# A change to a kernel

A Trainium2 kernel in raw Bass. Each change is traced through the code before it is run; then its result is given, and at the end why.

## The inputs

From the reference program:

~~~python
D_MODEL = 1024
BATCH = 1
SEQ = 512
DEPTH = 2
N_EVEN = (DEPTH + 1) // 2
N_ODD = DEPTH // 2
ALPHA = (2 * DEPTH) ** 0.25
BETA = (8 * DEPTH) ** -0.25
LN_EPS = 1e-5
MLSTM_HEADS = 4
RET_HEADS = 4
HEAD_DIM = D_MODEL // 8
MLSTM_W = MLSTM_HEADS * HEAD_DIM
RET_W = RET_HEADS * HEAD_DIM
CHUNK = 128
CONV_WIDTH = 4
IN0_SPLITS = (MLSTM_W, 2 * MLSTM_W, 3 * MLSTM_W, 4 * MLSTM_W,
              4 * MLSTM_W + MLSTM_HEADS, 4 * MLSTM_W + 2 * MLSTM_HEADS,
              4 * MLSTM_W + 2 * MLSTM_HEADS + RET_W,
              4 * MLSTM_W + 2 * MLSTM_HEADS + 2 * RET_W,
              4 * MLSTM_W + 2 * MLSTM_HEADS + 3 * RET_W)
IN0_COLS = 4 * MLSTM_W + 2 * MLSTM_HEADS + 4 * RET_W
DIL_HEADS = 8
DIL_DH = D_MODEL // 16
DIL_W = DIL_HEADS * DIL_DH
DIL_CONFIGS = ((128, 1), (512, 4), (2048, 16))
IN1_COLS = len(DIL_CONFIGS) * 3 * DIL_W
N_EXPERTS = 32
N_GROUPS = 4
EXPERTS_PER_GROUP = N_EXPERTS // N_GROUPS
TOP_K = 2
D_EXPERT = D_MODEL // 4
MOE_BLOCK = 128
def setup_inputs(seed: int = 0) -> dict:
    key = jax.random.key(seed)
    ks = jax.random.split(key, 18)
    f32 = jnp.float32
    def nrm(k, shape, scale):
        return jax.random.normal(k, shape, f32) * scale
    return {
        "x": nrm(ks[0], (BATCH, SEQ, D_MODEL), 1.0),
        "w_in_even": nrm(ks[1], (N_EVEN, D_MODEL, IN0_COLS), D_MODEL ** -0.5),
        "i_bias": nrm(ks[2], (N_EVEN, MLSTM_HEADS), 0.1),
        "f_bias": jnp.linspace(3.0, 6.0, MLSTM_HEADS)[None] + nrm(ks[3], (N_EVEN, MLSTM_HEADS), 0.1),
        "conv_w": nrm(ks[4], (N_EVEN, CONV_WIDTH, 2 * MLSTM_W), CONV_WIDTH ** -0.5),
        "conv_b": nrm(ks[5], (N_EVEN, 2 * MLSTM_W), 0.02),
        "mlstm_norm_g": 1.0 + nrm(ks[6], (N_EVEN, MLSTM_W), 0.02),
        "ret_norm_g": 1.0 + nrm(ks[7], (N_EVEN, RET_W), 0.02),
        "w_out_even": nrm(ks[8], (N_EVEN, MLSTM_W + RET_W, D_MODEL), (MLSTM_W + RET_W) ** -0.5 * BETA),
        "w_in_odd": nrm(ks[9], (N_ODD, D_MODEL, IN1_COLS), D_MODEL ** -0.5),
        "w_out_odd": nrm(ks[10], (N_ODD, DIL_W, D_MODEL), DIL_W ** -0.5 * BETA),
        "router_w": nrm(ks[11], (D_MODEL, N_EXPERTS), D_MODEL ** -0.5),
        "router_bias": nrm(ks[12], (N_EXPERTS,), 0.01),
        "w_gate": nrm(ks[13], (DEPTH, N_EXPERTS, D_MODEL, D_EXPERT), D_MODEL ** -0.5),
        "w_up": nrm(ks[14], (DEPTH, N_EXPERTS, D_MODEL, D_EXPERT), D_MODEL ** -0.5),
        "w_down": nrm(ks[15], (DEPTH, N_EXPERTS, D_EXPERT, D_MODEL), D_EXPERT ** -0.5 * BETA),
        "ln_g": 1.0 + nrm(ks[16], (DEPTH, 2, D_MODEL), 0.02),
        "ln_b": nrm(ks[17], (DEPTH, 2, D_MODEL), 0.02),
    }
def setup_inputs(seed=0):
    import zlib
    import numpy as np
    out = dict(_drawn_inputs(seed))
    spreads = {}
    factors = {'i_bias': 200.0, 'conv_b': 3.12, 'ret_norm_g': 3.468}
    for name, (base, spread) in spreads.items():
        noise = np.random.default_rng([zlib.crc32(name.encode()), seed]).standard_normal(out[name].shape)
        drawn = base * np.exp(spread * noise) if base else spread * noise
        out[name] = __import__('jax').numpy.asarray(drawn.astype(out[name].dtype))
    for name, factor in factors.items():
        out[name] = (out[name] * factor).astype(out[name].dtype)
    return out
~~~

## The kernel

This version passes the check below. Parts that the changes do not touch are left out, as marked.

~~~python
import concourse.bass as bass
from concourse import mybir
from contextlib import ExitStack, contextmanager
class Count:
    def __init__(self, eng, name="count"):
        self.eng, self.reg = eng, eng.alloc_register(name)
    def wait(self, sem, value, met):
        self.eng.reg_mov(self.reg, value)
        value = self.eng.snap(self.reg)
        self.eng.wait_ge(met, 1)
        self.eng.wait_ge(sem, value)
class Order:
# ... lines 13 to 30 left out
def trunk(nc, x, w_in_even, i_bias, f_bias, conv_w, conv_b, mlstm_norm_g, ret_norm_g, w_out_even,
# ... lines 32 to 36 left out
    P = 128
    T, D = x.shape[1], x.shape[2]
    NT, KT = T // P, D // P
    HD = D // 8
    NH = 4
    VW = HD + 1
    DH = D // 16
# ... lines 44 to 56 left out
    C = 512
# ... lines 58 to 64 left out
    with ctx:
        KB = 1024
        BASE = 20 * KB
        class Zone:
            def __init__(self, start, size):
                self.at, self.end = start, start + size
            def take(self, name, shape, dt):
                n = 1
                for s in shape[1:]:
                    n *= s
                n *= 2 if dt == bf16 else 4
                t = nc.alloc_sbuf_tensor_at(name, shape, dt, offset=self.at)
                self.at += (n + 31) // 32 * 32
                assert self.at <= self.end, name
                return t
        spare = Zone(4 * KB, 12 * KB)
        lnab = spare.take("lnab", [P, 2, D], f32)
        xs = spare.take("xs", [P, D], f32)
        router_z = Zone(12 * KB, 4 * KB)
# ... lines 84 to 86 left out
        low = Zone(BASE - 4 * KB, KB)
# ... lines 88 to 93 left out
        const = Zone(BASE, 18 * KB)
        ident = const.take("ident", [P, P], f32)
# ... lines 96 to 98 left out
        before = const.take("before", [P, P], bf16)
# ... lines 100 to 112 left out
        rwg1 = Zone(const.at + KB, KB).take("rwg1", [P, KT, E], f32)
        router_z = Zone(const.at, KB)
# ... lines 115 to 118 left out
        cwr = Zone(const.at, 4 * KB).take("cwr", [5, D], f32)
        lngb_z = Zone(const.at, 8 * KB)
# ... lines 121 to 123 left out
        lngb_z = Zone(const.at, 8 * KB)
        sc = [[lngb_z.take(f"sc{i}{b}", [P, T], f32) for b in range(2)] for i in range(2)]
        lngb_z = Zone(const.at, 8 * KB)
        dd1 = lngb_z.take("dd1", [P, 1280], f32)
        mbd = lngb_z.take("mbd", [P, NT, P], f32)
        wdx = Zone(const.at, 8 * KB).take("wdx", [P, 2, D], f32)
        lngb = const.take("lngb", [P, 2, D], f32)
# ... lines 131 to 137 left out
        h = Zone(BASE + 18 * KB, 16 * KB).take("h", [P, NT, D], f32)
        wgx = Zone(BASE + 18 * KB, 16 * KB).take("wgx", [P, 2, KT, F], f32)
        z = Zone(BASE + 18 * KB, 16 * KB)
# ... lines 141 to 143 left out
        z = Zone(XZ, 32 * KB)
# ... lines 145 to 147 left out
        z = Zone(R, 48 * KB)
        raw = [z.take(f"raw{i}", [P, 4, C], f32) for i in range(2)]
        wh = [z.take(f"wh{i}", [P, 4, C], f32r) for i in range(2)]
        wl = [z.take(f"wl{i}", [P, 4, C], f32r) for i in range(2)]
        z = Zone(R + 48 * KB, 90 * KB)
        zy = Zone(z.at, 32 * KB)
        ymt_hi = zy.take("ymt_hi", [P, NH, T], f32r)
        ymt_lo = zy.take("ymt_lo", [P, NH, T], f32r)
        yrt_hi = zy.take("yrt_hi", [P, NH, T], f32r)
        yrt_lo = zy.take("yrt_lo", [P, NH, T], f32r)
        qk = z.take("qk", [P, 2, 2, NH, T], f32)
        v = z.take("v", [P, 2, NT, NH, VW], f32)
        pads = Zone(z.at, 8 * KB)
        wif_hl = pads.take("wif_hl", [P, KT, P], f32r)
        glo = pads.take("glo", [64, T], f32)
        og = z.take("og", [P, 2, NT, NH * HD], f32)
        mb = z.take("mb", [P, NH, T], f32)
        rows = z.take("rows", [64, T], f32)
        mrow = z.take("mrow", [4, T], f32)
        zf = z.take("zf", [4, T], f32)
        ex = z.take("ex", [4, T], f32)
        gn = z.take("gn", [P, 2, NH * HD], f32)
        hm = z.take("hm", [P, NT, HD], f32)
        mvr = z.take("mvr", [P, 4 * NT, 2], f32)
        z = Zone(R + 48 * KB, 90 * KB)
        yo_hi, yo_lo = (Zone(z.at + i * 8 * KB, 8 * KB).take(s, [P, NT, T], f32r)
                        for i, s in enumerate(("yo_hi", "yo_lo")))
        early_z = Zone(z.at, 16 * KB)
        early = [early_z.take(f"early{i}", [P, 4, C], f32) for i in range(2)]
        qg0 = z.take("qg0", [P, NT, T], f32)
        kg0 = z.take("kg0", [P, NT, T], f32)
        pts = [[], []]
        pts[1].append(Zone(z.at, 8 * KB).take("pts10", [P, NT * T], f32))
        q12 = z.take("q12", [P, NT, 2, T], f32)
        pts[1].append(Zone(z.at, 8 * KB).take("pts11", [P, NT * T], f32))
        xt_t = Zone(z.at, 16 * KB).take("xt_t", [P, KT, T], f32)
        k12 = z.take("k12", [P, NT, 2, T], f32)
        tail_z = Zone(z.at, 6 * KB)
        place = tail_z.take("place", [P, T], f32)
        place1 = tail_z.take("place1", [P, T], f32)
        twice = tail_z.take("twice", [P, T], f32)
        pz = Zone(z.at, 16 * KB)
        near_t = pz.take("near_t", [P, 448], f32)
        jdiff = pz.take("jdiff", [P, 224], i32)
        quarter = pz.take("quarter", [P, 224], i32)
        rest = pz.take("rest", [P, 224], f32)
        jfloat = pz.take("jfloat", [P, 224], f32)
        pts[0] = [z.take(f"pts0{b}", [P, NT * T], f32) for b in range(2)]
        v3 = z.take("v3", [P, 3, NT, 8 * DH], f32)
        near1 = z.take("near1", [P, 2, 224], f32)
        wgu, wd = [], []
        for i, at in enumerate((34, 82, 130)):
            z = Zone(BASE + at * KB, 48 * KB)
            wgu.append(z.take(f"wgu{i}", [P, 2, 2, KT, F], f32))
            wd.append(z.take(f"wd{i}", [P, 2, 2, D], f32))
        z = Zone(BASE + 130 * KB, 32 * KB)
        y2 = [z.take(f"y2{i}", [P, 2 * D], f32) for i in range(NT)]
        A = BASE + 178 * KB
        ht = Zone(A, 16 * KB).take("ht", [P, KT, T], f32)
        z = Zone(A, 16 * KB)
        xg = [z.take(f"xg{i}", [P, D], f32) for i in range(3)]
        xgt = z.take("xgt", [P, KT, P], f32)
        z = Zone(A + 16 * KB, 8 * KB)
        yt = [z.take(f"yt{i}", [P, D], f32) for i in range(2)]
        cmp = Zone(A + 16 * KB, 3 * KB).take("cmp", [1, NOVER, E], f32)
        z = Zone(A + 16 * KB, 8 * KB)
        sel = z.take("sel", [P, NT, E], f32)
        msel = z.take("msel", [P, NT, E], f32)
        m8g = z.take("m8g", [P, NT, 4, 8], f32)
# ... lines 217 to 232 left out
        z = Zone(A + 24 * KB, 2 * KB)
# ... lines 234 to 249 left out
        z = Zone(20480 - 3 * KB, 3 * KB)
# ... lines 251 to 253 left out
        z = Zone(20480 - 3 * KB, 3 * KB)
# ... lines 255 to 258 left out
        z = Zone(20480 - 3 * KB, 3 * KB)
# ... lines 260 to 262 left out
        bank = [ctx.enter_context(nc.psum_tensor(f"bank{i}", [P, 512], f32)) for i in range(8)]
        m_dram = nc.dram_tensor("m_dram", [NH, T], f32).ap()
        y_rows = [nc.dram_tensor(f"y_rows{i}", [2 * T, D], f32).ap() for i in range(2)]
        h_rows = [nc.dram_tensor(f"h_rows{i}", [T, D], f32).ap() for i in range(2)]
# ... lines 267 to 270 left out
        ALL_LATE = 10 * 16
        small_ps, rw_steps = sem("taps_gates_columns_sums_in_psum"), sem("router_weights_summed_centred")
        SUMMED, CENTRED = 1, 2
        TAPS, GATES, COLUMNS, SUMS = 1, 2, 3, 4
        tile_out, stat_ready, n_ready = (sem(s) for s in ("out_tiles_done", "ln_stats_ready", "normed_ready"))
        rt_a, h_added = sem("router_xt_ready"), sem("h_tiles_added")
        early_consts, gate_dve, gate_act = (sem(s) for s in
            ("identity_and_gate_zeros_ready", "gate_steps_dve", "gate_steps_act"))
        IDENT, ZEROED = 1, 2
        READ, NEG_ABS, ROWS, UC = 1, 2, 3, 4
        W_HI, SOFTPLUS, EXP_NEG_M = 1, 2, 3
        ln_in = sem("ln_in")
        consts = sem("consts_ready")
        xt_ps, xt_h, xt_l = sem("xt_in_psum"), sem("xt_hi_ready"), sem("xt_lo_ready")
        raw_in = [sem("raw_in0"), sem("raw_in1")]
        raw_first, first_hi, first_lo = sem("raw_first_half_in"), sem("w_first_half_hi"), sem("w_first_half_lo")
        w_hi, w_lo = sem("w_hi_ready"), sem("w_lo_ready")
        unit_done = sem("unit_done")
        act_o, dve_o, pool_o = sem("act_order"), sem("dve_order"), sem("pool_order")
        gate_lo = sem("gate_w_lo")
        silu_done = sem("qk_silu_done")
        bank_done = sem("even_bank_done")
        kept = [sem(f"even_bank_kept{i}") for i in range(4)]
        m_rows = sem("m_rows_stored_and_broadcast")
        M_STORED, M_BROADCAST = 16, 32
        s_ready, d_ready, pt_ready, o_ready = (sem(s) for s in
            ("scores_ready", "decay_ready", "weights_ready", "heads_out_ready"))
        mbd_ready, o_read, y_done = (sem(s) for s in
            ("masked_m_ready", "heads_out_read", "y_done"))
        ln_out = [sem("ln_out_even_tiles"), sem("ln_out_odd_tiles")]
# ... lines 301 to 306 stand in the diff
        rows_out, xg_clear = sem("h_rows_stored"), sem("xg_cleared")
        xgt_first = sem("first_xgt_parts")
        xg_in = [[sem(f"rows_gathered{l}{i}") for i in range(3)] for l in range(2)]
        rt_ps, lg_ps, lt_ready, raw_ps, z_ready, aff_ready = (sem(s) for s in
            ("router_xt_in_psum", "logit_parts_in_psum", "logit_parts_ready", "raw_logits_in_psum", "logits_ready",
             "affinities_ready"))
        oh_ready, cnt_ps, blk_ready, ab_ready, tb_ps, tb_ready = (sem(s) for s in
            ("onehots_ready", "counts_in_psum", "blocks_ready", "table_terms_ready",
             "tables_in_psum", "tables_ready"))
        wgu_in = [[[sem(f"gate_up_half_in{l}{i}{v}") for v in range(2)] for i in range(3)] for l in range(2)]
        gu_half = [sem(f"gate_up_first_half_done{l}") for l in range(2)]
        wd_in = [[sem(f"down_in{l}{i}") for i in range(3)] for l in range(2)]
        wdx_in, wgx_in, moe_done = (sem(s) for s in ("extra_down_in", "extra_gate_up_in", "moe_done"))
        xs_scaled, xs_ready = ([sem(f"{s}{l}") for l in range(2)] for s in
            ("residual_rows_scaled", "residual_rows_ready"))
        y_out = [[sem(f"rows_scattered{l}{i}") for i in range(2)] for l in range(2)]
        (xg_tr, xgt_a, xgt_d, gu_done, sg_ready, hh_ready, ht_tr, ht_sb, dn_done, ya_ready,
         yd_ready, idx_ready) = (
            [sem(f"{s}{l}") for l in range(2)] for s in
            ("rows_turned", "xgt_ready_act", "xgt_ready_dve", "gate_up_done", "silu_ready",
             "hidden_ready", "hidden_transposed", "hidden_t_ready", "down_done", "y_ready_act",
             "y_ready_dve", "pool_indices"))
        y2_in = [sem(f"y2_in{t}") for t in range(NT)]
        near_ready = sem("distances_ready")
        s2_ready, nm_ready, p_ready = (sem(s) for s in ("odd_scores", "odd_neg_max", "odd_weights"))
        t_ready, pta, ptd, o2_ready = (sem(s) for s in
            ("odd_weights_t", "odd_wt_act", "odd_wt_dve", "odd_heads_out"))
        pn_ready, yh, yl = sem("odd_weights_divided"), sem("odd_y_hi"), sem("odd_y_lo")
        out_stored = sem("out_stored")
# ... lines 336 to 363 left out
        CHUNK_COL = (0, C, 3 * C, 2 * C, IN_QR, IN_QR + C, IN_QR + 2 * C, IN_QR + 3 * C)
        block = ctx.enter_context(nc.Block())
        @block.sync
        def _(sp):
            for t in range(NT):
                sp.dma_start(h[:, t, :], x[0, t * P:(t + 1) * P, :]).then_inc(x_in[t], 16)
            for i in range(2):
                part = xe[2 * i * P:2 * (i + 1) * P, 0:C].rearrange("(k p) c -> p k c", p=P)
# ... lines 372 to 376 left out
            def load_ln(n):
                if n == 1 or n == 3:
                    sp.wait_ge(dn_done[n // 2], 4)
                if n == 2:
                    sp.wait_ge(ln_in, 2 * 32)
                    sp.wait_ge(place_ready, 1)
                for i, w in enumerate((ln_g, ln_b)):
                    sp.dma_start((lngb if n % 2 else lnab)[:, i, :], w[n // 2, n % 2:n % 2 + 1, :].to_broadcast([P, D]))\
                      .then_inc(ln_in, 16)
# ... lines 386 to 417 left out
                if q is not None:
                    sp.wait_ge(dn_done[l], q - 2)
                load_down(l, s, experts)
            def odd_unit(m):
                (g, o), dst = ODD[m // 2], raw_of(U_ODD + m, m % 2)
                w = xo.rearrange("(p k) c -> p k c", k=KT)[:, 4 * (m % 2):4 * (m % 2) + 4, :]
                if o is None:
                    sp.dma_start(dst[:, :, :], w[:, :, 2 * C:3 * C]).then_inc(raw_in[m % 2], 16)
                    return
                src = w.rearrange("p k (g s o c) -> p k g s o c", g=3, s=3, o=2)
                for i in range(2):
                    part = src[:, :, i + 1, 2, o, :] if g is None else src[:, :, g, i, o, :]
                    sp.dma_start(dst[:, :, 256 * i:256 * (i + 1)], part).then_inc(raw_in[m % 2], 16)
            def expert_weights(l):
                refill(l, 0, (7,), 3, at=1)
                for q in range(4, NFIX):
                    refill(l, q % 3, (2 * q, 2 * q + 1), q)
                sp.wait_ge(blk_ready, l + 1)
                iters = sp.value_load(ni[0:1, 0:1], min_val=1, max_val=3)
                with sp.Fori(0, iters) as it:
                    for j in range(TRIP):
                        e = [sp.value_load(be[0:1, ds(2 * TRIP * it + (2 * j + b), 1)], min_val=0, max_val=E - 1)
                             for b in range(2)]
                        load_pair(l, (NFIX + j) % 3, e, TRIP * it + (NFIX + j))
                e = [sp.value_load(be[0:1, ds(2 * TRIP * iters + b, 1)], min_val=0, max_val=E - 1) for b in range(2)]
                load_pair(l, NFIX % 3, e, TRIP * iters + NFIX)
                return iters
            def load_y(l):
                sp.wait_ge(moe_done, l + 1)
# ... lines 447 to 453 stand in the diff
                    sp.wait_ge(consts, 1)
                sp.dma_start(y_rows[l][at:at + 2 * P, :].rearrange("(p c) d -> p c d", c=2),
                             lnab[:, 0:1, :].to_broadcast([P, 2, D])).then_inc(y_zero, 16)
            for u in range(1, 2 * 8):
                load_unit(u, u % 2, xe, u % 2 * 4 * P, slice(CHUNK_COL[u // 2], CHUNK_COL[u // 2] + C))
                if 4 <= u < 12:
                    zero_rows(u - 4)
            sp.wait_ge(y_zero, 8 * 16)
            load_ln(0)
            for u in range(4):
                half, c = u // 2, u % 2
                if u == 3:
                    sp.wait_ge(o_ready, 8)
                    for t in range(NT):
                        sp.dma_start(h[:, t, :], x[0, t * P:(t + 1) * P, :]).then_inc(x_in[t], 16)
                load_unit(U_WOUT + u, c, woe, half * 4 * P, slice(c * C, (c + 1) * C))
            sp.wait_ge(unit_done, U_WOUT + 2)
            load_gate_up(0, 0, (0, 1))
            sp.wait_ge(xt_ps, KT + 2 * NH)
            load_gate_up(0, 2, (5,), at=1)
            load_down(0, 2, (4, 5))
            sp.wait_ge(unit_done, U_WOUT + 2 + 2)
            load_down(0, 1, (2, 3))
            sp.wait_ge(w_lo, U_ODD + 2)
            load_down(0, 0, (0, 1))
            sp.wait_ge(tile_out, NT)
            load_gate_up(0, 1, (2, 3), parts=(0,))
            sp.wait_ge(unit_done, U_ODD + 2)
            load_gate_up(0, 1, (2, 3), parts=(1,))
            sp.wait_ge(rows_out, 16 * NT)
            load_gate_up(0, 2, (4,))
            sp.wait_ge(xg_in[0][0], 16)
            load_extra(0)
            iters = expert_weights(0)
# ... lines 488 to 493 stand in the diff
                odd_unit(m)
                if m == 8:
                    load_ln(2)
            for c in range(2):
                load_unit(U_WOUT2 + c, c, woo, 0, slice(c * C, (c + 1) * C))
            sp.wait_ge(unit_done, U_WOUT2 + 2)
            load_gate_up(1, 0, (0, 1))
            sp.wait_ge(w_lo, U_WOUT2 + 2 + 2)
            load_down(1, 0, (0, 1))
            sp.wait_ge(yl, 4)
            load_pair(1, 2, (4, 5))
            sp.wait_ge(tile_out, 2 * NT)
            load_gate_up(1, 1, (2, 3), parts=(1,))
            sp.wait_ge(unit_done, U_WOUT2 + 2 + 2)
            load_gate_up(1, 1, (2, 3), parts=(0,))
            sp.wait_ge(rows_out, 2 * 16 * NT)
            load_down(1, 1, (2, 3))
            sp.wait_ge(xg_in[1][0], 16)
# ... lines 512 to 517 stand in the diff
            sp.wait_ge(out_stored, 16 * NT)
        @block.gpsimd
        def _(pool):
            link = Order(pool, pool_o)
            column_reg = pool.alloc_register("column")
            def column(value):
                pool.reg_mov(column_reg, value)
                return pool.snap(column_reg, min_val=0, max_val=NCOL - 1)
            link(pool.memset(ident[:, :], 0.0))
            pool.affine_select(out=ident[:, :], in_=ident[:, :], compare_op=ALU.not_equal, fill=1.0,
                               base=0, pattern=[[-1, P]], channel_multiplier=1).then_inc(early_consts, 1)
            pool.memset(wif_hl[:, :, :].bitcast(f32), 0.0).then_inc(early_consts, 1)
            pool.memset(mask[:, :], 0.0)
            pool.memset(before[:, :], 1.0)
            pool.memset(ones_bf[:, :], 1.0)
            pool.memset(one[:, :], 1.0)
            pool.memset(rows[:, :], 0.0)
            pool.memset(ones[:, :], 1.0)
            pool.memset(lnab[:, 0, :], 0.0)
            pool.memset(v[:, 0, :, :, HD:VW], 1.0)
            pool.memset(v[:, 1, :, :, HD:VW], 1.0)
            for i in range(NH):
                pool.memset(lgam[:, i:i + 1], LOG_GAMMA[i])
            exact = dict(allow_small_or_imprecise_dtypes=True)
            pool.iota(dist[:, :], pattern=[[1, T]], base=0, channel_multiplier=-1, **exact)
            pool.iota(row128[:, :], pattern=[[1, P]], base=0, channel_multiplier=0, **exact)
            pool.iota(e64[:, :], pattern=[[B, E]], base=0, channel_multiplier=0, **exact)
            link(pool.iota(dst_of[:, :, :], pattern=[[1, 2], [2 * P, NT]], base=-EMPTY,
                           channel_multiplier=2, **exact))
            pool.affine_select(out=mask[:, :], in_=mask[:, :], compare_op=ALU.is_ge, fill=BIG,
# ... lines 548 to 641 left out
        def _(act):
# ... lines 643 to 783 left out
            def experts(l):
# ... lines 785 to 828 left out
                def first_rows(t):
                    act.wait_ge(y2_in[t], 16 * (l + 1))
                    act.activation(h[:, t, :], y2[t][:, 0:D], ACT.Identity, scale=ga[:, 0, t:t + 1]).then_inc(y2_first, 1)
# ... lines 832 to 847 left out
            def turned_half(half):
                act.wait_ge(ls_ready, half + 1)
                for t in (2 * half, 2 * half + 1):
                    act.activation(h[:, t, C:D], bank[4 + t][:, :], ACT.Identity, scale=rstd[:, t:t + 1],
                                   bias=nmr[:, 8 + t:9 + t]).then_inc(n_act, 1)
                for k in range(KT):
                    act.wait_ge(xt_tr, KT // 2 * half + k // 2 + 1)
                    act.activation(xt_t[:, k, 256 * half:256 * (half + 1)], turned(half, k), ACT.Identity,
# ... lines 856 to 937 left out
        def _(dve):
            link = Order(dve, dve_o)
            dve.sem_inc(w_lo, 2)
            def split_xt(base, tiles):
                for k in tiles:
                    dve.wait_ge(xt_h, base + k + 1)
                    dve.tensor_tensor(xt_lo[:, k, :], bank[k][:, :], xt_hi[:, k, :], ALU.subtract)\
                       .then_inc(xt_l, 1)
# ... lines 946 to 957 left out
            def slot_terms():
                dve.wait_ge(consts, 1)
                dve.tensor_reduce(fold[:, :], ident[:, :].rearrange("p (g e) -> p e g", e=E), AX.X, ALU.add)
# ... lines 961 to 1083 left out
            def y_turned(n):
                dve.wait_ge(xt_h, KT + n + 1)
                hi, lo = (yrt_hi, yrt_lo) if n >= NH else (ymt_hi, ymt_lo)
                dve.tensor_tensor(lo[:, n % NH, :], bank[4 + n % NH][:, :], hi[:, n % NH, :], ALU.subtract)\
                   .then_inc(xt_l, 1)
# ... lines 1089 to 1097 left out
            def centre_router():
                dve.wait_ge(small_ps, SUMS)
                dve.tensor_copy(bwb[:, :, :], bank[7][:, 2 * E:4 * E].rearrange("p (l e) -> p l e", e=E))
                for l, w in enumerate((rw, rwg1)):
                    ins = dve.scalar_tensor_tensor(w[:, :, :], bank[7][:, None, E * l:E * (l + 1)].to_broadcast([P, KT, E]),
                                                   -1.0 / D, w[:, :, :], ALU.mult, ALU.add)
# ... lines 1104 to 1170 left out
            def tile_stats(t, s):
                return dve.bn_stats(stat[:, 2 * t + s, :], h[:, t, s * C:(s + 1) * C])
            def out_norm(l):
                def add(t, c):
                    hs = h[:, t, c * C:(c + 1) * C]
# ... lines 1176 to 1212 left out
            def layer_norm():
# ... lines 1214 to 1218 left out
                for t in range(NT):
                    dve.scalar_tensor_tensor(h[:, t, 0:C], h[:, t, 0:C], mv[:, t, 0:1], lngb[:, 0, 0:C],
                                             ALU.subtract, ALU.mult)
                    link(dve.scalar_tensor_tensor(h[:, t, C:D], bank[4 + t][:, :], mv[:, t, 0:1], lngb[:, 0, C:D],
# ... lines 1223 to 1307 left out
            def experts(l):
# ... lines 1309 to 1323 left out
                def keep_y(par):
                    dve.tensor_copy(yt[par][:, 512:D], bank[6][:, :]).then_inc(yd_ready[l], 1)
# ... lines 1326 to 1331 left out
                def gate_diagonal(n):
                    if n >= 2:
                        dve.wait_ge(ga_ps, 2 * NT * l + n - 1)
                    dve.tensor_scalar(rw[:, 4 * (n % 2):4 * (n % 2) + 4, :].rearrange("p k e -> p (k e)"), ident[:, :],
                                      ga[:, n // NT, n % NT:n % NT + 1], None, ALU.mult).then_inc(ga_diag, 1)
                def last_places():
# ... lines 1338 to 1344 left out
                    dve.tensor_tensor(place[:, :], place[:, :], place1[:, :], ALU.add).then_inc(place_ready, 1)
# ... lines 1346 to 1372 left out
            def add_second(t, l):
                dve.wait_ge(y2_first, NT * l + t + 1)
                dve.scalar_tensor_tensor(h[:, t, :], y2[t][:, D:2 * D], ga[:, 1, t:t + 1], h[:, t, :], ALU.mult, ALU.add)\
                   .then_inc(y2_both, 1)
            def add_last(t, l):
                hs = h[:, t, 0:C]
                dve.wait_ge(y2_both, NT * l + t + 1)
                dve.wait_ge(halves_ps, 2 * (NT * l + t) + 1)
                link(dve.tensor_tensor(hs, hs, bank[t][:, :], ALU.add))
                tile_stats(t, 0)
                dve.wait_ge(halves_ps, 2 * (NT * l + t) + 2)
                return dve.bn_stats(stat[:, 2 * t + 1, :], bank[4 + t][:, :])
            def scales_and_left(half):
                at = 2 * half
                for t in (at, at + 1):
                    ins = dve.bn_aggr(mv[:, t, :], stat[:, 2 * t:2 * t + 2, :])
                link(ins)
                rsqrt(mv[:, at:at + 2, 1], 2, at)
                dve.scalar_tensor_tensor(nmr[:, 8 + at:10 + at], mv[:, at:at + 2, 0], -1.0, rstd[:, at:at + 2],
                                         ALU.mult, ALU.mult).then_inc(ls_ready, 1)
                dve.wait_ge(ls_ready, half + 1)
                for t in (at, at + 1):
                    dve.tensor_scalar(h[:, t, 0:C], h[:, t, 0:C], rstd[:, t:t + 1], nmr[:, 8 + t:9 + t],
                                      ALU.mult, ALU.add).then_inc(n_dve, 1)
            def split_turned(half, ks):
                cols = slice(256 * half, 256 * (half + 1))
                for k in ks:
                    dve.wait_ge(xt_a, KT * half + k + 2)
                    link(dve.tensor_copy(xt_hi[:, k:k + 2, cols], xt_t[:, k:k + 2, cols]))
                    dve.tensor_tensor(xt_lo[:, k:k + 2, cols], xt_t[:, k:k + 2, cols], xt_hi[:, k:k + 2, cols],
                                      ALU.subtract).then_inc(xt_l, 1)
            def turn_and_split():
                for t in range(2):
# ... lines 1406 to 1418 stand in the diff
                split_turned(1, (0, 2, 4, 6))
            def gain_and_bias():
                dve.wait_ge(xt_tr, KT)
                dve.wait_ge(ln_in, 2 * 32)
                for t in range(NT):
                    link(dve.tensor_tensor(h[:, t, :], h[:, t, :], lngb[:, 0, :], ALU.mult))
                    link(dve.tensor_tensor(h[:, t, :], h[:, t, :], lngb[:, 1, :], ALU.add))
            for t in range(NT):
                dve.wait_ge(x_in[t], 32)
            out_norm(0)
            route(0)
            experts(0)
            turn_and_split()
            def q_scales():
                for i in range(8):
                    ins = dve.memset(qsc[64 * (i % 2):64 * (i % 2) + 64, i // 2:i // 2 + 1], DH ** -0.5 / SLOPES[i])
                for a in range(4):
                    for i in range(2):
                        ins = dve.memset(acol[32 * a:32 * (a + 1), i:i + 1], float((127 + i) * a))
                link(ins)
            def distances():
                dve.wait_ge(near_ready, 1)
                far_ = near_t[:, :].rearrange("p (g c) -> p g c", g=2)
                link(dve.tensor_scalar(near0[:, :], near0[:, :], acol[:, 0:1], None, ALU.add))
                link(dve.tensor_scalar(near_t[:, 0:256], near0[:, :], 0.0, -BIG, ALU.is_gt, ALU.mult))
                link(dve.scalar_tensor_tensor(near0[:, P:256], near0[:, P:256], 0.0, near_t[:, P:256], ALU.add, ALU.add))
                link(dve.tensor_scalar(near_t[:, 0:P], near0[:, 0:P], -float(P), -BIG, ALU.is_lt, ALU.mult))
                link(dve.tensor_tensor(near0[:, 0:P], near0[:, 0:P], near_t[:, 0:P], ALU.add))
                link(dve.tensor_scalar(near1[:, :, :], near1[:, :, :], acol[:, 1:2], None, ALU.add))
# ... lines 1448 to 1561 left out
            for t in range(NT):
                add_second(t, 1)
                ins = add_last(t, 1)
# ... lines 1565 to 1567 left out
        def _(pe):
            pe.sem_inc(unit_done, 2)
            def keep_warm(n, b=7):
                for _ in range(n):
                    pe.matmul(bank[b][:, :], ident[:, :], dist[:, :], start=True, stop=True)
# ... lines 1573 to 1577 left out
            for t in range(NT):
                pe.wait_ge(x_in[t], 16)
                for k in range(KT):
                    ins = pe.transpose(bank[k][:, t * P:(t + 1) * P], h[:, t, k * P:(k + 1) * P], ident[:, :])
                    if t == NT - 1:
                        ins.then_inc(xt_ps, 1)
            def taps():
                pe.wait_ge(cw_in, 32)
                pe.wait_ge(xt_l, KT)
                for k in range(8):
                    ins = pe.transpose(bank[6][:, 5 * k:5 * k + 5], cwr[0:5, k * P:(k + 1) * P], ident[0:5, 0:5])
# ... lines 1589 to 1598 left out
            def u_cols():
                pe.wait_ge(gate_dve, ROWS)
                for t in range(NT):
                    ins = pe.transpose(bank[4][:, 64 * t:64 * t + 64], rows[:, t * P:(t + 1) * P], ident[0:64, 0:64])
# ... lines 1603 to 1607 left out
            def even_part(u, tiles):
# ... lines 1609 to 1614 left out
                for i in tiles:
                    if half == 0 and c:
                        pe.wait_ge(kept[i], c)
                    for kk in range(4):
# ... lines 1619 to 1621 left out
                        if c == 0 and i == 0:
                            pe.wait_ge(xt_l, k + 1)
# ... lines 1624 to 1633 left out
            def out_part(c, tiles):
                if tiles[0] == 0:
                    pe.wait_ge(w_lo, U_WOUT + c + 3)
                    pe.wait_ge(xt_l, KT + NH)
                for i in tiles:
                    if c == 0:
                        pe.wait_ge(kept[i], 8)
                    else:
                        pe.wait_ge(xt_l, KT + NH + i + 1)
# ... lines 1643 to 1657 left out
            def turn_added(l, t):
                pe.wait_ge(h_added, NT * l + t + 1)
                for k in range(KT):
                    ins = pe.transpose(bank[t + k // 4 * 4][:, k % 4 * P:(k % 4 + 1) * P], h[:, t, k:D:KT], ident[:, :])
# ... lines 1662 to 1703 left out
            def scores(n):
# ... lines 1705 to 1711 left out
                if n == NH:
                    pe.wait_ge(xt_l, KT + NH)
# ... lines 1714 to 1734 left out
            def y_turn(n):
                pe.wait_ge(y_done, n + 1)
                pe.wait_ge(pt_ready, 2 * NH if n >= NH else NH)
                for t in range(NT):
                    ins = pe.transpose(bank[4 + n % NH][:, t * P:(t + 1) * P],
                                       og[:, n // NH, t, (n % NH) * HD:(n % NH + 1) * HD], ident[:, :])
# ... lines 1741 to 1757 left out
            for n in range(NH):
                even_part(8 + n, first)
                mix(n)
                even_part(8 + n, last)
                if n + 1 < NH:
                    scores(n + 1)
            even_part(12, whole)
            for n in range(NH):
                y_turn(n)
            even_part(13, first)
            scores(4)
            even_part(13, last)
            scores(5)
            mix(4)
            even_part(14, first)
            scores(6)
            mix(5)
            even_part(14, last)
            scores(7)
            mix(6)
            even_part(15, first)
            mix(7)
            even_part(15, last)
            out_part(0, first)
            y_turn(4)
            y_turn(5)
            out_part(0, last)
            y_turn(6)
            y_turn(7)
# ... lines 1787 to 1792 stand in the diff
                for t in range(NT):
                    for s in range(t + 1):
                        ins = pe.matmul(bank[5][:, t * E:(t + 1) * E], (before if s == t else ones_bf)[:, :],
                                        ohs[:, s, :], start=(s == 0), stop=(s == t))
                for s in range(NT):
                    ins = pe.matmul(bank[5][:, P:P + E], ones_bf[:, :], ohs[:, s, :],
                                    start=(s == 0), stop=(s == NT - 1))
                ins.then_inc(cnt_ps, 1)
            def experts(l):
                pe.wait_ge(ab_ready, l + 1)
                for c in range(8):
                    ins = pe.matmul(bank[6][:, 0:2 * NCOL], aoh[:, c, :], bv[:, c, :],
                                    start=(c == 0), stop=(c == 7))
                ins.then_inc(tb_ps, 1)
                keep_warm(5, 5)
                def turn(q, s):
                    if not isinstance(q, int) or q:
                        pe.wait_ge(xgt_a[l], q)
                        pe.wait_ge(xgt_d[l], q)
                    for k in range(KT):
                        ins = pe.transpose(bank[k // 4][:, (k % 4) * P:(k % 4 + 1) * P], xg[s][:, k:D:KT],
                                           ident[:, :])
                    ins.then_inc(xg_tr[l], 1)
                def gate_up(q, s, loaded, first, extra=False):
                    pe.wait_ge(wgu_in[l][s][0], loaded)
                    if not first:
                        pe.wait_ge(xgt_a[l], q + 1)
                        pe.wait_ge(xgt_d[l], q + 1)
                        pe.wait_ge(hh_ready[l], q)
# ... lines 1822 to 1835 left out
                    ins.then_inc(gu_done[l], 1)
                def hidden_t(q, first):
                    pe.wait_ge(hh_ready[l], q + 1)
                    if not first:
                        pe.wait_ge(ht_sb[l], q)
                    for k in range(2):
                        ins = pe.transpose(bank[4][:, k * P:(k + 1) * P], hh[:, k:F:2], ident[:, :])
                    ins.then_inc(ht_tr[l], 1)
                def residual(q, first):
                    if first:
                        pe.wait_ge(tb_ready, l + 1)
                    else:
                        pe.wait_ge(ya_ready[l], q)
                        pe.wait_ge(yd_ready[l], q)
                    pe.wait_ge(xs_ready[l], q + 1)
                    for n in range(2):
                        pe.matmul(bank[5 + n][:, :], ident[:, :], xs[:, n * C:(n + 1) * C], start=True, stop=False)
                def down(q, s, extra=False):
                    pe.wait_ge(ht_sb[l], q + 1)
                    for n in range(2):
                        for k in range(2):
                            for b in range(2):
                                w = wdx[:, k, :] if extra and b else wd[s][:, b, k, :]
                                ins = pe.matmul(bank[5 + n][B * b:B * (b + 1), :], htt[:, k, B * b:B * (b + 1)],
                                                w[:, n * 512:(n + 1) * 512], start=False, stop=(k == 1))
                    ins.then_inc(dn_done[l], 1)
                def broadcast_gates(n):
                    pe.wait_ge(ga_diag, 2 * NT * l + n + 1)
                    pe.matmul(bank[7 if n // NT else 3][:, n % NT * P:(n % NT + 1) * P], ones[:, :],
# ... lines 1865 to 1880 stand in the diff
                for q in range(NFIX):
                    s, n = q % 3, (q + 1) % 3
                    if q == 3:
                        pe.wait_ge(wgx_in, 32 * (l + 1))
                    gate_up(q, s, 64 * (q // 3 + 1) - (32 if q >= 3 and s == 0 else 0), q == 0, q == 3)
                    if 1 <= q <= 2 * NT:
                        broadcast_gates(q - 1)
                    pe.wait_ge(xg_in[l][n], 16 * ((q + 1) // 3 + 1))
                    turn(q + 1, n)
                    hidden_t(q, q == 0)
                    residual(q, q == 0)
                    pe.wait_ge(wd_in[l][s], 32 * (q // 3 + 1) - (16 if q >= 3 and s == 0 else 0))
                    if q == 3:
                        pe.wait_ge(wdx_in, 16 * (l + 1))
                    down(q, s, q == 3)
                pe.wait_ge(blk_ready, l + 1)
                iters = pe.value_load(ni[0:1, 0:1], min_val=1, max_val=3)
                with pe.Fori(0, iters) as it:
                    for j in range(TRIP):
                        q, q0 = TRIP * it + (NFIX + j), NFIX + j
                        s, n = q0 % 3, (q0 + 1) % 3
                        gate_up(q, s, (TRIP // 3 * 64) * it + 64 * (q0 // 3 + 1) - (0 if s else 32), False)
                        pe.wait_ge(xg_in[l][n], (TRIP // 3 * 16) * it + 16 * ((q0 + 1) // 3 + 1))
                        turn(q + 1, n)
                        hidden_t(q, False)
                        residual(q, False)
                        pe.wait_ge(wd_in[l][s], (TRIP // 3 * 32) * it + 32 * (q0 // 3 + 1) - (0 if s else 16))
                        down(q, s)
                last, s = TRIP * iters + NFIX, NFIX % 3
                gate_up(last, s, (TRIP // 3 * 64) * iters + 64 * (NFIX // 3 + 1) - 32, False)
                hidden_t(last, False)
                residual(last, False)
                pe.wait_ge(wd_in[l][s], (TRIP // 3 * 32) * iters + 32 * (NFIX // 3 + 1) - 16)
                down(last, s)
                add_last_rows()
            router(0)
            experts(0)
            def turn_half(half):
                pe.wait_ge(n_act, 2 * half + 2)
                pe.wait_ge(n_dve, 2 * half + 2)
                if half:
                    pe.wait_ge(xt_a, 4)
                for k in range(KT):
                    for j in range(2):
                        ins = pe.transpose(turned(half, k)[:, j * P:(j + 1) * P], h[:, 2 * half + j, k:D:KT], ident[:, :])
                    if k % 2:
                        ins.then_inc(xt_tr, 1)
            def first_part(v, half):
                if half == 0:
                    pe.wait_ge(w_lo, U_ODD + v + 3)
                pe.wait_ge(xt_l, 2 * KT + 4 * half + 2 * (v + 1))
                cols = slice(256 * half, 256 * (half + 1))
                for i in range(4):
# ... lines 1934 to 1940 stand in the diff
                            ins = pe.matmul(bank[i][:, cols], wp[v][:, kk, i * P:(i + 1) * P], xp[:, k, cols],
                                            start=(k == 0 and n == 0), stop=(k == 7 and n == 2))
                    if half and v and i < 3:
                        ins.then_inc(bank_done, 1)
                if half:
                    ins.then_inc(unit_done, 1)
            turn_half(0)
            first_part(0, 0)
            turn_half(1)
            first_part(1, 0)
            first_part(0, 1)
            first_part(1, 1)
            def odd_part(v, tiles):
                c, half, slot = v // 2, v % 2, v % 2
                g, o = ODD[c]
                if tiles[0] == 0:
                    pe.wait_ge(w_lo, U_ODD + v + 3)
                for i in tiles:
                    if half == 0:
                        pe.wait_ge(kept[i], 8 + c)
                    for kk in range(4):
                        k = 4 * half + kk
                        for n, (xp, wp) in enumerate(((xt_hi, wh), (xt_hi, wl), (xt_lo, wh))):
                            if o is None:
                                a, b = in_order(xp, k, i), wp[slot][:, kk, :]
                            elif g is None:
                                a, b = by_residue(xp, k, i), wp[slot][:, kk, :]
                            else:
                                a, b = wp[slot][:, kk, i * P:(i + 1) * P], xp[:, k, :]
# ... lines 1970 to 1997 left out
            def weights_t(n):
                t, st = n % NT, 4 + 2 * (n % 2)
                pe.wait_ge(pn_ready, n + 1)
                for k in range(0 if t else 1, 4):
                    for b in range(2):
                        ins = pe.transpose(bank[st + b][:, k * P:(k + 1) * P], sc[n % 2][b][:, k * P:(k + 1) * P],
                                           ident[:, :])
# ... lines 2005 to 2122 left out
~~~

## The check

Each version is built for the chip and then run in the instruction-level simulator with its race detector on. The run must end, and the outputs must be finite and agree with the reference within bounds. A version can fail by a data race, a semaphore race, a deadlock, NaN or inf, wrong values, a read of memory that it has not written, or a refusal by the build. The simulator fills memory that was never written with NaN and refuses most reads of bytes that still belong to an earlier tile. The race detector takes semaphore waits and drains, with what follows from them, as order. Queue order serves between TensorE's matmuls and transposes, except in the row-tile case below; on another engine it does not order a compute instruction's write after an earlier compute instruction's read, whatever the distance. It also counts as data races, when nothing orders them, two engines on one PSUM bank and 32-partition quadrant, reads included; two matmuls from different row tiles of one tiling mode into one bank and quadrant; and two Pool instructions in which different Q7 cores both read or both write the same 16 partitions, the cores being counted from each operand's start partition. A wait on an engine's compute instruction covers its earlier compute instructions. Most reads of SBUF or PSUM bytes last written under another tensor's name are refused, padding included.

## Change 1, to the kernel above

~~~diff
--- before.py
+++ after.py
@@ -301,6 +301,7 @@
         ga_diag, halves_ps, ls_ready, n_act, n_dve, xt_tr, xt_a = (sem(s) for s in
             ("gate_diagonals_ready", "last_rows_halves_in_psum", "tail_scales_ready", "tail_normed_act",
              "tail_normed_dve", "odd_xt_in_psum", "odd_xt_gain_bias"))
+        PLACED, TILES_READ = 1, 2
         y_zero, ga_ps, last_in, place_ready, y2_first, y2_both = (sem(s) for s in
             ("y_rows_zeroed", "gates_broadcast_in_psum", "last_rows_targets_ready", "last_rows_places_ready",
              "first_rows_scaled", "both_rows_added"))
@@ -447,7 +448,6 @@
                 for t in range(NT):
                     sp.dma_start(y2[t][:, :], y_rows[l][2 * t * P:2 * (t + 1) * P, :]
                                  .rearrange("(p c) d -> p (c d)", c=2)).then_inc(y2_in[t], 16)
-                load_ln(2 * l + 1)
             def zero_rows(n):
                 l, at = n // 4, 2 * P * (n % 4)
                 if n == 0:
@@ -488,6 +488,7 @@
             load_y(0)
             for m in range(2):
                 odd_unit(m)
+            load_ln(1)
             sp.wait_ge(dn_done[0], TRIP * iters + (NFIX + 1))
             for m in range(2, 18):
                 sp.wait_ge(w_lo, U_ODD + m + 1)
@@ -512,6 +513,7 @@
             load_extra(1)
             expert_weights(1)
             load_y(1)
+            load_ln(3)
             for t in range(NT):
                 wait_ln(sp, t)
                 sp.dma_start(out[0, t * P:(t + 1) * P, :], h[:, t, :]).then_inc(out_stored, 16)
@@ -1406,13 +1408,14 @@
                     add_second(t, 0)
                     ins = add_last(t, 0)
                 add_second(2, 0)
-                add_second(3, 0)
                 link(ins)
                 scales_and_left(0)
                 split_unit(U_ODD, 0)
                 split_turned(0, (0, 2))
+                add_second(3, 0)
                 add_last(2, 0)
-                link(add_last(3, 0))
+                add_last(3, 0).then_inc(place_ready, 1)
+                dve.wait_ge(place_ready, TILES_READ)
                 split_turned(0, (4, 6))
                 scales_and_left(1)
                 split_unit(U_ODD + 1, 1)
@@ -1787,6 +1790,9 @@
             out_part(1, whole)
             pe.wait_ge(xt_l, KT + 2 * NH)
             out_and_logits(0, yrt_hi, yrt_lo, U_WOUT + 2, False)
+            def add_right(l, t):
+                pe.wait_ge(y2_both, NT * l + t + 1)
+                pe.matmul(bank[4 + t][:, :], ident[:, :], h[:, t, C:D], start=False, stop=True).then_inc(halves_ps, 1)
             def router(l):
                 keep_warm(4)
                 pe.wait_ge(oh_ready, l + 1)
@@ -1865,16 +1871,17 @@
                               rw[:, 4 * (n % 2):4 * (n % 2) + 4, :].rearrange("p k e -> p (k e)"),
                               start=True, stop=True).then_inc(ga_ps, 1)
                 def add_last_rows():
-                    pe.wait_ge(place_ready, l + 1)
+                    pe.wait_ge(place_ready, 2 * l + PLACED)
                     pe.wait_ge(ya_ready[l], TRIP * iters + (NFIX + 1))
                     pe.wait_ge(yd_ready[l], TRIP * iters + (NFIX + 1))
                     for t in range(NT):
                         to = place[:, t * P:(t + 1) * P]
                         pe.matmul(bank[t][:, :], to, yt[NFIX % 2][:, 0:C], start=True, stop=True).then_inc(halves_ps, 1)
                         pe.matmul(bank[4 + t][:, :], to, yt[NFIX % 2][:, C:D], start=True, stop=False)
-                        pe.wait_ge(y2_both, NT * l + t + 1)
-                        pe.matmul(bank[4 + t][:, :], ident[:, :], h[:, t, C:D], start=False, stop=True)\
-                          .then_inc(halves_ps, 1)
+                        if l or t < NT - 1:
+                            add_right(l, t)
+                    if l == 0:
+                        keep_warm(4, 0)
                 pe.wait_ge(xg_in[l][0], 16)
                 turn(0, 0)
                 keep_warm(1, 5)
@@ -1934,7 +1941,8 @@
                     if v == 0 and half == 0 and i == 0:
                         pe.wait_ge(xt_a, KT)
                     if v == 0 and half == 0 and i == 2:
-                        pe.wait_ge(xt_l, 2 * KT + 3)
+                        add_right(0, NT - 1)
+                        pe.wait_ge(place_ready, TILES_READ)
                     for kk in range(4):
                         k = 4 * v + kk
                         for n, (xp, wp) in enumerate(((xt_hi, wh), (xt_hi, wl), (xt_lo, wh))):
~~~

### Trace

1. Hunks in order.
   - New names `PLACED, TILES_READ = 1, 2`, which are values of `place_ready`.
   - SP: `load_ln(2 * l + 1)` leaves `load_y`; `load_ln(1)` now follows `odd_unit(0..1)`, and `load_ln(3)` follows `load_y(1)`. Buffer `lngb`, semaphores `dn_done`, `ln_in`.
   - DVE `turn_and_split`: `add_second(3, 0)` moves below `split_turned(0, (0, 2))`; `add_last(3, 0)` increments `place_ready` in place of a `link`, then DVE waits for 2. Buffers `y2[3]`, `h`, banks 3 and 7.
   - PE: `add_right(l, t)` is factored out, on bank 4+t, `y2_both`, `halves_ps`.
   - PE `add_last_rows`: waits for `2 * l + PLACED`, leaves out the right half of tile 3 at l=0, and adds `keep_warm(4, 0)` on bank 0.
   - PE `first_part`: at i == 2, `add_right(0, 3)` and a wait for `TILES_READ` replace the wait `xt_l >= 2 * KT + 3`.

2. Values of `place_ready`. Layer 0's `last_places` gives 1, `add_last(3, 0)` gives 2, and layer 1's `last_places` gives 3. PE waits for 1 at l=0 and `2 * 1 + 1` = 3 at l=1. SP's `load_ln(2)` waits for 1. All the increments come from DVE, so the values agree and no wait can be met by a different engine's increment.

3. SP moves. `load_ln(1)` still waits for `dn_done[0] >= 4`, by which time the extra pair in `wdx` (q=3) is consumed. The two loads ahead of it are `odd_unit(0)` and `odd_unit(1)`, which wait for nothing in their printed bodies. `ln_in` still rises in the order 0, 1, 2, 3. `gain_and_bias` waits for 64, which `load_ln(1)` supplies. This closes.

4. Does `keep_warm(4, 0)` overwrite bank 0 before DVE reads it? PE's preceding `add_right(0, 2)` waits for `y2_both >= 3`, which is `add_second(2, 0)`. On DVE that comes after `add_last(0)` and `add_last(1)`, and a wait on an instruction covers its earlier ones. The read of bank 0 is therefore finished, and the banks of tiles 2 and 3 are untouched. Closed by `pe.wait_ge(y2_both, NT * l + t + 1)`.

5. Is the open accumulation in bank 7 kept? `start=True` for tile 3 writes bank 7, and `add_right(0, 3)` later adds with `start=False`. Between them PE writes bank 0, the `turned(0, k)` tiles, and banks 0 and 1 in `first_part`. The definition of `turned` is left out. The printed DVE order before the change let `turn_half(0)` run before `add_last(2)` and `add_last(3)` read banks 2, 3, 6, 7, so half 0 cannot lie there. The Trainium skill's PSUM page limits the clearing of `has_written` to the bank and quadrants written, so bank 7's partial sum survives.

6. Is there a cycle? `halves_ps` reaches 7 in `add_last_rows`. `first_part(0, 0)` needs `xt_l >= 18`; with a base of KT + 2·NH = 16, `split_turned(0, (0, 2))` supplies it. DVE then runs `add_second(3)`, giving `y2_both` = 4. `add_last(2)` needs 5 and 6, and `add_last(3)` needs 7 and 8. PE at i=2 waits for `y2_both >= 4`, issues the eighth half, then waits for `place_ready >= 2`, which `add_last(3)` raises. DVE goes on to `split_turned(0, (4, 6))`. No cycle. Banks 2 and 3 have been read when PE writes them, which replaces the removed `xt_l` wait.

7. The remaining moved read: `add_second(3, 0)` reads `y2[3][:, D:2 * D]` later than before. Does anything reuse those bytes by then? The lines that define `XZ` and `R` are left out, so the bases are inferred from printed waits.
   - `wgu0` occupies BASE+34 to BASE+66 KB. It is loaded after `unit_done >= U_WOUT + 2`; with the initial 2, that means all the input units are done and xt is free.
   - `wd0` at 66 to 82 KB is loaded after `w_lo >= U_ODD + 2`, when the `raw` buffers are consumed.
   - `wgu1` at 82 to 114 KB waits for the split weights, and `wd1` at 114 to 130 KB follows the work on the 16 KB of `ymt_hi` and `ymt_lo`.
   - This matches `XZ` = BASE+34 and `R` = BASE+66. The sum also closes: 66 + 48 + 90 = 204 KB, the end of the `A + 24 KB` zone of 2 KB with A at 178.

8. Addresses in the zone from R+48 = BASE+114 KB. `yo_*` and `early` do not advance `z`. `qg0` is 4·512·4 = 8 KB (114–122) and `kg0` 8 KB (122–130). `q12` is 16 KB (130–146). `xt_t` is then `Zone(z.at, 16 * KB)`, so 146–162, with 2 KB per k. `y2` starts at BASE+130, 8 KB each: `y2[2]` is 146–154 and `y2[3]` is 154–162. The half `D:2D` of `y2[3]` is 158–162 KB. `xt_t[:, 6]` and `xt_t[:, 7]` start at 146 + 12 = 158 KB, which are the same bytes.

9. Who writes `xt_t`, and after what? ACT `turned_half(0)` writes `xt_t[:, k, 0:256]` for k = 0..7. Its waits are `ls_ready >= 1` and `xt_tr >= k // 2 + 1`. `ls_ready` comes from `scales_and_left(0)`, and `xt_tr` from `turn_half(0)`, which needs only `n_act >= 2` and `n_dve >= 2`. Both now precede `add_second(3, 0)` on DVE. Previously `add_second(3, 0)` stood before `scales_and_left(0)`, so the increment of `ls_ready` covered it.

10. Could a DVE wait order the two accesses the other way? `split_turned(0, (0, 2))` waits for `xt_a` at 2 and 4, which covers k = 0..3 only. ACT's writes for k = 6 and 7 are ordered neither before nor after the DVE read of `y2[3]`. No ACT wait for `y2_both` of 4 stands in the printed `turned_half`. `split_unit(U_ODD, 0)` and two split pairs also delay DVE, so ACT has probably finished k = 6 and 7 by then, and the read would find `xt_t`'s data. `y2[2]` overlaps k = 0..3, but `add_second(2, 0)` still precedes `scales_and_left(0)`, so that read is safe.

11. Weighing. The semaphore values, bank 0, bank 7 and the handshake at i=2 all hold. The moved `add_second(3, 0)` loses its ordering with ACT's reuse of `y2[3]`'s bytes as `xt_t`. That is an unordered access on every schedule. The read may also be refused because the bytes were written under another name, but that depends on which engine gets there first. A data race is forecast; the risk in it is that the bases of `XZ` and `R` are inferred.

Verdict before the run: it fails with a data race (chance of passing: 8 in 100).

### Result

The version failed with a data race.

~~~text
RaceCondition: Single-core race (core 0)
READ(y23_163) without proper synchronization with prior op WRITE(xt_t_140) which is Activation instruction #257, but this READ is only synchronized with Activation instructions through #254.
Prior Instruction I-3204 : ACT Activation wait:S[odd_xt_in_psum]>=4 out=[dt.float32@xt_t_140_set+3072:[[4096, 128], [1, 256]]] in=[dt.float32@bank1_set:[[512, 128], [1, 256]], dt.float32@lnx_58_set+14:[[16, 128], [1, 1]], dt.float32@lnx_58_set+6:[[16, 128], [1, 1]], 0] func=ActivationFunctionType.Identity  update:S[odd_xt_gain_bias]++1
Current Instruction I-4952 : DVE TensorScalarPtr wait:S[first_rows_scaled]>=4 out=[dt.float32@h_101_set+3072:[[4096, 128], [1, 1024]]] in=[dt.float32@y23_163_set+1024:[[2048, 128], [1, 1024]], dt.float32@ga_191_set+7:[[8, 128], [1, 1]], dt.float32@h_101_set+3072:[[4096, 128], [1, 1024]]] op0=AluOpType.mult reverse0=False op1=AluOpType.add reverse1=False apply_transpose=False is_tensor_scalar_addr=False is_scalar_tensor_tensor=True is_tensor_tensor_scan=False negate_second_output=False  update:S[both_rows_added]++1
~~~

## Trying a fix

Steps 8 to 10 found it: ACT #257, at `xt_t` offset 3072 (k = 6), races the DVE read of `y23` from element 1024, ordered only through #254. ACT must await `add_second(3, 0)` before k = 6; waiting there keeps the delayed add.

~~~diff
--- before.py
+++ after.py
@@ -854,4 +854,6 @@
                                    bias=nmr[:, 8 + t:9 + t]).then_inc(n_act, 1)
                 for k in range(KT):
+                    if half == 0 and k == 6:
+                        act.wait_ge(y2_both, NT)
                     act.wait_ge(xt_tr, KT // 2 * half + k // 2 + 1)
                     act.activation(xt_t[:, k, 256 * half:256 * (half + 1)], turned(half, k), ACT.Identity,
~~~

The fourth `y2_both` follows the read of `y2[3]`, so k = 6 and k = 7 write afterwards. DVE needs only `xt_a` of 4 before that add, and ACT reaches 6 first; PE's wait for `xt_a` of 8 does not hold the add back. Tiles k = 4 and 5 follow `first_rows(3)` through `n_act` and `xt_tr`. The left-out `turned` and ACT lines are the remaining risk, a moderate one. Chance of passing: 88 in 100.

The patched version passed the check.

The run confirms that the wait for `y2_both` before k = 6 removes the reported race without a deadlock; the patched version was not run on a chip. The patch cures the fault. It gives up an overlap: ACT's k = 6 and 7 of half 0, and through `xt_a` the start of `first_part(0, 0)`, now follow `add_second(3, 0)`. Putting that call back before `scales_and_left(0)` would be another mend, at the cost of the delayed add. That ACT calls `first_rows(3)` before `turned_half(0)` rests on left-out lines.

## Why change 1 failed

The rule is the check's: two engines' accesses to the same bytes, at least one of them a write, need an order by waits or drains. Before the change, `ls_ready` gave it: `add_second(3, 0)` stood ahead of `scales_and_left(0)`, whose increment releases `turned_half(0)`. A chip would likely be harmed too (not run): the Trainium skill says the engines are unsynchronised except through semaphores, so DVE could add normalised `xt_t` values in place of expert rows.

The trace in hindsight. The forecast was right, and steps 8 to 10 decided it. Counting back one ACT write per k makes #254 k = 3, as step 10 had it. Steps 7 and 8 rested on left-out definitions of `XZ` and `R`; the reported pair bears out the overlap. Step 5 inferred where `turned` lies; the message shows only bank 1 for k = 6. Step 10 guessed that ACT would finish first; the message lists the write as the prior op. The handshake of steps 2 and 6 remains in the patched version, which passed.

To carry over. When an access is moved later on its queue past a semaphore increment, check in bytes whether that increment was what released another engine to reuse the buffer the access still needs, and whether any other wait still orders the two.
